# A change to a kernel

A Trainium2 kernel in raw Bass. Each change is traced through the code before it is run; then its result is given, and at the end why.

## The inputs

From the reference program:

~~~python
D_MODEL = 1024
BATCH = 1
SEQ = 512
DEPTH = 2
ATT_WIDTH = D_MODEL // 2
ATT_HEADS = 8
HEAD_DIM = ATT_WIDTH // ATT_HEADS
Q_BLOCK = 128
GMLP_WIDTH = D_MODEL // 4
GMLP_GROUPS = 4
GMLP_GROUP_DIM = GMLP_WIDTH // GMLP_GROUPS
CHUNK = 128
CONV_WIDTH = D_MODEL // 4
CONV_GROUPS = 4
CONV_K = 3
MIX_WIDTH = ATT_WIDTH + GMLP_WIDTH + CONV_WIDTH
SPLIT_SIZES = (ATT_WIDTH, ATT_WIDTH, ATT_WIDTH, ATT_HEADS,
               GMLP_WIDTH, GMLP_WIDTH,
               CONV_WIDTH, CONV_WIDTH, CONV_WIDTH)
IN_COLS = sum(SPLIT_SIZES)
PEER_HEADS = 8
N_KEYS = 128
N_EXPERTS = N_KEYS * N_KEYS
PEER_TOPK = 16
D_KEY = 256
D_HALF = D_KEY // 2
PEER_CHUNK = 128
EPS = 1e-6
kernel_name = "hybrid_fox_gmlp_conv_peer"
_drawn_inputs = setup_inputs
def setup_inputs(seed: int = 0) -> dict:
    key = jax.random.key(seed)
    ks = jax.random.split(key, 16)
    f32 = jnp.float32
    nrm = lambda k, shp: jax.random.normal(k, shp, dtype=f32)
    return {
        "x": nrm(ks[0], (BATCH, SEQ, D_MODEL)),
        "norm1_g": 1.0 + 0.05 * nrm(ks[1], (DEPTH, D_MODEL)),
        "w_in": nrm(ks[2], (DEPTH, D_MODEL, IN_COLS)) * D_MODEL ** -0.5,
        "b_forget": 3.0 + 0.5 * nrm(ks[3], (DEPTH, ATT_HEADS)),
        "sgu_norm_g": 1.0 + 0.05 * nrm(ks[4], (DEPTH, GMLP_WIDTH)),
        "w_spatial": nrm(ks[5], (DEPTH, GMLP_GROUPS, CHUNK, CHUNK)) * CHUNK ** -0.5,
        "b_spatial": 1.0 + 0.1 * nrm(ks[6], (DEPTH, GMLP_GROUPS, CHUNK)),
        "conv_w": nrm(ks[7], (DEPTH, CONV_K, CONV_WIDTH)) * CONV_K ** -0.5,
        "mix_norm_g": 1.0 + 0.05 * nrm(ks[8], (DEPTH, MIX_WIDTH)),
        "w_out": nrm(ks[9], (DEPTH, MIX_WIDTH, D_MODEL)) * MIX_WIDTH ** -0.5,
        "norm2_g": 1.0 + 0.05 * nrm(ks[10], (DEPTH, D_MODEL)),
        "w_query": nrm(ks[11], (DEPTH, D_MODEL, PEER_HEADS * D_KEY)) * D_MODEL ** -0.5,
        "sub_keys": nrm(ks[12], (DEPTH, 2, N_KEYS, D_HALF)) * D_HALF ** -0.5,
        "expert_u": nrm(ks[13], (DEPTH, N_EXPERTS, D_MODEL)) * D_MODEL ** -0.5,
        "expert_v": nrm(ks[14], (DEPTH, N_EXPERTS, D_MODEL)) * PEER_HEADS ** -0.5,
        "final_g": 1.0 + 0.05 * nrm(ks[15], (D_MODEL,)),
    }
def setup_inputs(seed=0):
    import zlib
    import numpy as np
    out = dict(_drawn_inputs(seed))
    spreads = {}
    factors = {}
    for name, (base, spread) in spreads.items():
        noise = np.random.default_rng([zlib.crc32(name.encode()), seed]).standard_normal(out[name].shape)
        drawn = base * np.exp(spread * noise) if base else spread * noise
        out[name] = __import__('jax').numpy.asarray(drawn.astype(out[name].dtype))
    for name, factor in factors.items():
        out[name] = (out[name] * factor).astype(out[name].dtype)
    return out
~~~

## The kernel

This version passes the check below. Parts that the changes do not touch are left out, as marked.

~~~python
from contextlib import ExitStack
import concourse.bass as bass
from concourse import mybir
ALU = mybir.AluOpType
ACT = mybir.ActivationFunctionType
AX = mybir.AxisListType
F32 = mybir.dt.float32
BF16 = mybir.dt.bfloat16
U32 = mybir.dt.uint32
P = 128
EPS = 1e-6
NEG = -3.0e38
MASKED = -1e30
SLAB = 512
NSLAB = 3
RING = 6
T_LAG, V_LAG, O_LAG, AT_LAG = 2, 3, 4, 5
DEEP = 3
NBUF = 8
GROUP = 2
BODY = 8
PARTS = 8
EARLY = 6
def trunk_kernel(nc, x_d, norm1_g, w_in, b_forget, sgu_g, w_spatial, b_spatial, conv_w, mix_g, w_out,
                 norm2_g, w_query, sub_keys, uv, final_g, out_d):
    L = norm1_g.shape[0]
    T, D = x_d.shape
    TILES = T // P
    DC = D // P
    H = b_forget.shape[1]
    AW = D // 2
    DH = AW // H
    GW = sgu_g.shape[1]
    GG = w_spatial.shape[2]
    GD = GW // GG
    CW = conv_w.shape[3] * P
    CC = CW // P
    AC = AW // P
    GC = GW // P
    KEYS = sub_keys.shape[3]
    NE = uv.shape[0] // L
    PH = w_query.shape[3] // 2 // P
    UNITS = 2 * PH
    K = 16
    SLOTS = PH * K
    HC = PH // 2
    CS = HC * K
    SCALE = float(DH) ** -0.5
    NQ = UNITS // (SLAB // P)
    LOOP = SLOTS // PARTS // BODY
    O_Q, O_K, O_V = 0, AW, 2 * AW
    O_F = 3 * AW
    O_G = O_F + H
    O_C = O_G + 2 * GW
    N_IN = 6
    N_OUT = D // SLAB
    SLABS = N_IN + N_OUT + NQ + 1
    S_F, S_C, S_G, S_V, S_Q, S_K, S_O = 0, 1, 2, 3, 4, 5, 6
    S_QY = S_O + N_OUT
    UN = TILES * H
    order = [("T1", i, f) for i in range(TILES) for f in range(2)]
# ... lines 62 to 68 left out
        order += [("P", s - T_LAG)] if T_LAG <= s < UN + T_LAG else []
        order += [("AT", (s - AT_LAG) // H)] if s >= AT_LAG and (s - AT_LAG) % H == H - 1 else []
    order += [(n, f, i) for f in range(N_OUT) for i in range(TILES) for n in ("OA", "OG", "OC")]
    order += [("T2", i, f) for i in range(TILES) for f in range(2)]
    for c in range(NQ):
        order += [("QA", c)] + ([("SA", c - 1)] if c else [])
    order += [("QB", 0), ("SA", NQ - 1)]
    for c in range(1, EARLY):
        order += [("QB", c), ("SB", c - 1)]
    order += [("SB", EARLY - 1)]
    def late(q):
        return range(EARLY + 2 * q, min(EARLY + 2 * q + 2, UNITS)) if q >= 0 else ()
    for q in range(PARTS):
        order += [("SB", c) for c in late(q - 2)] + [("QB", c) for c in late(q)]
    assert not late(PARTS - 3)
    place = {key: n for n, key in enumerate(order)}
    PER = len(order)
    def turn(l, *key):
        return l * PER + place[key]
    ctx = ExitStack()
    with ctx:
        def sb(name, shape, dt=F32):
            return ctx.enter_context(nc.sbuf_tensor(name, shape, dt))
        def sem(name):
            return ctx.enter_context(nc.semaphore(name))
        banks = [ctx.enter_context(nc.psum_tensor(f"bank{n}", [P, 512], F32)) for n in range(8)]
        x = sb("x", [P, TILES, D])
        h_nat = sb("h_nat", [P, TILES, D])
        wide = sb("wide", [P, TILES, DC, P])
        arena = sb("arena", [P, NBUF, 2 * D])
        slabs = [sb(f"slab{n}", [P, DC * SLAB]) for n in range(NSLAB)]
        scores = sb("scores", [P, TILES, UNITS, KEYS])
# ... lines 101 to 114 left out
        eidx = sb("eidx", [P, 2, SLOTS], U32)
# ... lines 116 to 122 left out
        flat = arena[:].rearrange("p a b -> p (a b)")
        def cut(region, at, shape):
            n = 1
            for s in shape:
                n *= s
            v = region[:, at:at + n]
            if len(shape) == 2:
                v = v.rearrange("p (a b) -> p a b", a=shape[0])
            return v, at + n
        at = 0
        qT, at = cut(flat, at, [AC, T])
        kT, at = cut(flat, at, [AC, T])
        v_nat, at = cut(flat, at, [TILES, AW])
        negF, at = cut(flat, at, [H, T])
        mixT, at = cut(flat, at, [DC, T])
        ug, at = cut(flat, at, [TILES, 2 * GW])
        TB = T - P
        qyA, _ = cut(gain[:], 0, [2, SLAB])
        sflat = scores[:].rearrange("p a b c -> p (a b c)")
        at = 0
        logit, at = cut(sflat, at, [DEEP, T])
        prob, at = cut(sflat, at, [DEEP, T])
        probT, at = cut(sflat, at, [2, T])
        o_att, at = cut(sflat, at, [2, AW])
        at = 0
        zpad, at = cut(sflat, at, [CC, T + 2])
        y_cv, at = cut(sflat, at, [CC, T])
        c_c, at = cut(sflat, at, [CC, T])
        vn, at = cut(sflat, at, [TILES, GW])
        zf, at = cut(sflat, at, [4, T])
        sgu_b, at = cut(sflat, at, [GW])
        wsp, at = cut(sflat, at, [GG, P])
        assert at <= TILES * UNITS * KEYS, at
        wflat = wide[:].rearrange("p a b c -> p (a b c)")
        qyB = [cut(region, n * TB, [TB])[0] for region in (gain[:], wflat) for n in range(2)]
        class Scratch:
            def __init__(self, region, at):
                self.cand, at = cut(region, at, [K * K])
                self.vals, at = cut(region, at, [2 * HC, K])
                kidx, at = cut(region, at, [2 * HC, K])
                self.top, at = cut(region, at, [HC, K])
                tidx, at = cut(region, at, [HC, K])
                tsel, at = cut(region, at, [CS])
                self.tself, at = cut(region, at, [CS])
                self.epart, at = cut(region, at, [2, CS])
                self.onehot, at = cut(region, max(at, UNITS // 2 * KEYS), [CS * K])
                assert at <= region.shape[1]
                self.kidx, self.tidx, self.tsel = kidx.bitcast(U32), tidx.bitcast(U32), tsel.bitcast(U32)
        first_scratch, later_scratch = Scratch(flat, 2 * AC * T), Scratch(sflat, 0)
        def scratch(t, c):
            return later_scratch if t or c else first_scratch
        def chunk_no(l, t, c):
            return 2 * (l * TILES + t) + c
        junk = wflat[:, 0:D]
        ss, ms, rstd = stat[:, 0:4], stat[:, 4:8], stat[:, 8:12]
        ssm = stat[:, 12:24]
        rm = stat[:, 24:36]
        rmax, nmax = stat[:, 84:87], stat[:, 87:90]
        rsum, rinv = stat[:, 90:93], stat[:, 93:96]
        gs, gr = stat[:, 44:60], stat[:, 60:76]
        dn = stat[:, 76:84]
        s_const = sem("const_loaded")
        s_layer = sem("layer_const_loaded")
        s_gain = sem("gain_loaded")
# ... lines 187 to 189 left out
        free = [sem(f"bank{n}_free") for n in range(RING)]
        s_vec = sem("vector_step")
        s_act = sem("scalar_step")
        s_sq = sem("square_summed")
        s_ms = sem("mean_square_ready")
        s_rms = sem("inverse_rms_ready")
        s_h = sem("h_ready")
# ... lines 197 to 207 left out
        s_oh = sem("head_out_ready")
        s_x = sem("x_mixed")
        s_sc = sem("exp_scores_ready")
        s_idx = sem("routing_ready")
        s_gexp = sem("gate_logits_ready")
        s_stage = sem("index_staged")
        s_land = [sem(f"slot_landed{n}") for n in range(NBUF)]
# ... lines 215 to 223 left out
        def wait_full(eng, l, *key):
            n = turn(l, *key)
            eng.wait_ge(full[n % RING], n // RING + 1)
            return banks[n % RING]
        def wait_free(eng, l, *key):
            n = turn(l, *key)
            if n >= RING:
                eng.wait_ge(free[n % RING], n // RING)
            return banks[n % RING]
        def is_full(ins, l, *key):
            ins.then_inc(full[turn(l, *key) % RING], 1)
        def is_free(ins, l, *key):
            ins.then_inc(free[turn(l, *key) % RING], 1)
        last_turn = [("CC", CC - 1), ("CB", CC - 1), ("G", TILES - 1), ("V", TILES - 1), ("Q", AC - 1), ("K", AC - 1)]
        last_turn += [("OC", f, TILES - 1) for f in range(N_OUT)]
        last_turn += [("QA", 0)] + [("QB", (f + 1) * (SLAB // P) - 1) for f in range(NQ)]
        rms_of_layer = [rstd, gr, rm, rstd]
        RMS = len(rms_of_layer)
        def acc_banks(t):
            return banks[6:8] if t % 2 == 0 else banks[4:6]
        def slab_no(l, s):
            return l * SLABS + s
        def slab_view(l, s, cols=SLAB):
            return slabs[slab_no(l, s) % NSLAB][:, 0:DC * cols].rearrange("p (c n) -> p c n", c=DC)
        def wait_slab(eng, l, s):
            n = slab_no(l, s)
            loads = sum(2 if m % SLABS == 0 else 1 for m in range(n % NSLAB, n + 1, NSLAB))
            eng.wait_ge(s_slab[n % NSLAB], 16 * loads)
        block = ctx.enter_context(nc.Block())
        @block.sync
        def _(sp):
            sp.dma_start(x[:], x_d.rearrange("(i p) d -> p i d", p=P)).then_inc(s_const, 16)
            for l in range(L):
                def parameters():
                    if l:
                        sp.wait_ge(s_xe, l * TILES)
                    sp.dma_start(gain[:], norm1_g[l:l + 1, :].broadcast_to([P, D])).then_inc(s_gain, 16)
                    sp.dma_start(sgu_b[:], sgu_g[l:l + 1, :].broadcast_to([P, GW])).then_inc(s_layer, 16)
                    sp.dma_start(wsp[:], w_spatial[l]).then_inc(s_layer, 16)
                    sp.dma_start(bsp[:], b_spatial[l]).then_inc(s_layer, 16)
                    sp.dma_start(mixg[:], mix_g[l]).then_inc(s_layer, 16)
                    sp.dma_start(cw[:], conv_w[l]).then_inc(s_layer, 16)
                    sp.dma_start(bf[:], b_forget[l].unsqueeze(1)).then_inc(s_layer, 16)
                    sp.dma_start(keysT[:], sub_keys[l]).then_inc(s_layer, 16)
# ... lines 268 to 302 left out
        def _(pool):
# ... lines 304 to 317 left out
            def inverse_roots(n, dst):
                pool.wait_ge(s_ms, n + 1)
                nc.gpsimd.tensor_tensor(dst, dst, neghalf[:, 0:dst.shape[1]], ALU.pow).then_inc(s_rms, 1)
            def gather_chunk(n0, t, c0):
                with pool.Fori(0, CS // BODY) as it:
                    for b in range(BODY):
                        j = b % NBUF
                        pool.wait_ge(s_used, it * BODY + (n0 + b + 1))
                        pool.nop(nofuse=True)
                        nc.gpsimd.tensor_copy(stage[:, j:j + 1],
                                              eidx[:, t % 2, bass.ds(it * BODY + (c0 + b), 1)])\
                          .then_inc(s_stage, 1)
                        pool.wait_ge(s_stage, it * BODY + (n0 + b + 1))
                        pool.nop(nofuse=True)
                        nc.gpsimd.indirect_dma_start(
                            arena[:, j, :], None, uv,
                            bass.IndirectOffsetOnAxis(ap=stage[:, j:j + 1], axis=0)).then_inc(s_land[j], 16)
            for l in range(L):
# ... lines 336 to 339 left out
                    inverse_roots(l * RMS + k, dst)
                for t in range(TILES):
                    n0 = (l * TILES + t) * SLOTS
                    for c in range(2):
                        pool.wait_ge(s_idx, chunk_no(l, t, c) + 1)
                        gather_chunk(n0 + c * CS, t, c * CS)
            inverse_roots(L * RMS, rstd)
        @block.scalar
        def _(act):
            steps = [0]
            def step(ins):
                steps[0] += 1
                ins.then_inc(s_act, 1)
                act.wait_ge(s_act, steps[0])
            def copy_out(dst, l, *key, scale=1.0):
                b = wait_full(act, l, *key)
                n = 1
                for s in dst.shape[1:]:
                    n *= s
                is_free(nc.scalar.activation(dst, b[0:dst.shape[0], 0:n].rearrange("p (a b) -> p a b", a=dst.shape[1])
                                             if len(dst.shape) == 3 else b[0:dst.shape[0], 0:n],
                                             ACT.Copy, scale=scale), l, *key)
            squared = [0]
            def square(src, total):
                if squared[0]:
                    act.wait_ge(s_sq, squared[0])
                squared[0] += 1
                nc.scalar.activation(junk[:, 0:src.shape[1]], src, ACT.Square, accum_out=total).then_inc(s_sq, 1)
            act.wait_ge(s_const, 16)
            for l in range(L):
# ... lines 370 to 393 left out
                for i in range(TILES):
                    act.wait_ge(s_og, l * TILES + i + 1)
                    square(ug[:, i, 0:GW], ssm[:, 4 + i:5 + i])
                for s in range(UN + O_LAG):
                    if s < UN:
                        d, W = s % DEEP, (s // H + 1) * P
                        act.wait_ge(s_nmax, l * UN + s + 1)
                        nc.scalar.activation(prob[:, d, 0:W], logit[:, d, 0:W], ACT.Exp, bias=nmax[:, d:d + 1],
                                             accum_out=rsum[:, d:d + 1]).then_inc(s_exp, 1)
# ... lines 403 to 405 left out
                    if s >= O_LAG and (s - O_LAG) % H == H - 1:
                        act.wait_ge(s_oh, l * UN + s - O_LAG + 1)
                        i = (s - O_LAG) // H
                        square(o_att[:, i % 2, :], ssm[:, i:i + 1])
                for i in range(TILES):
                    act.wait_ge(s_x, l * TILES + i + 1)
                    square(x[:, i, :], ss[:, i:i + 1])
                for i in range(TILES):
                    copy_out(wide[:, i, 0:DC // 2, :], l, "T2", i, 0)
                def gate_exp(t, c):
                    act.wait_ge(s_gexp, chunk_no(l, t, c) + 1)
                    top = scratch(t, c).top
                    nc.scalar.activation(top, top, ACT.Exp).then_inc(s_sc, 1)
                for c in range(NQ):
                    copy_out(qyA[:, c % 2, :], l, "QA", c)
                    if c >= 3:
                        copy_out(scores[:, 0, 4 * c - 4:4 * c, :], l, "SA", c - 1)
                copy_out(qyB[0], l, "QB", 0)
                copy_out(scores[:, 0, UNITS - 4:UNITS, :], l, "SA", NQ - 1)
                for c in range(1, EARLY):
                    copy_out(qyB[c % 4], l, "QB", c)
                    copy_out(scores[:, 1:TILES, c - 1, :], l, "SB", c - 1)
                copy_out(scores[:, 1:TILES, EARLY - 1, :], l, "SB", EARLY - 1)
                gate_exp(0, 0)
                for t in range(TILES):
                    for q in range(PARTS):
                        if t == 0:
                            for c in late(q - 1):
                                copy_out(qyB[c % 4], l, "QB", c)
                        if q == PARTS // 2 - 1:
                            gate_exp(t, 1)
                        if q == PARTS - 1 and t + 1 < TILES:
                            gate_exp(t + 1, 0)
                        if q % (PARTS // 2) == 0:
                            act.wait_ge(s_idx, chunk_no(l, t, q // (PARTS // 2)) + 1)
                        c0 = q * LOOP * BODY
                        n0 = (l * TILES + t) * SLOTS + c0
                        with act.Fori(0, LOOP) as it:
                            nc.scalar.activation(gstage[:], gate[:, t % 2, bass.ds(it * BODY + c0, BODY)], ACT.Copy)
                            for b in range(0, BODY, GROUP):
                                group = slice(b, b + GROUP)
                                done = n0 + b + GROUP
                                act.wait_ge(s_dot, it * BODY + done)
                                nc.scalar.activation(gelu[:, group], dots[:, group], ACT.Gelu_apprx_tanh)\
                                  .then_inc(s_ge, GROUP)
                                act.wait_ge(s_ge, it * BODY + done)
                                for k in range(b, b + GROUP):
                                    nc.scalar.activation(wts[:, k:k + 1], gelu[:, k:k + 1], ACT.Copy,
                                                         scale=gstage[:, k:k + 1]).then_inc(s_w, 1)
                                act.wait_ge(s_w, it * BODY + done)
                                for k in range(b, b + GROUP):
                                    act.wait_ge(s_used, it * BODY + (n0 + k + 1))
                                    nc.scalar.activation(diag[:, k % NBUF, :], ident[:], ACT.Copy,
                                                         scale=wts[:, k:k + 1]).then_inc(s_dg, 1)
            for i in range(TILES):
                act.wait_ge(s_xe, (L - 1) * TILES + i + 1)
                square(x[:, i, :], ss[:, i:i + 1])
        @block.vector
        def _(dve):
            V = nc.vector
            steps = [0]
            squares = [0]
            def step(ins):
                steps[0] += 1
                ins.then_inc(s_vec, 1)
                dve.wait_ge(s_vec, steps[0])
            def copy_out(dst, l, *key):
                b = wait_full(dve, l, *key)
                n = 1
                for s in dst.shape[1:]:
                    n *= s
                src = b[:, 0:n].rearrange("p (a b) -> p a b", a=dst.shape[1]) if len(dst.shape) == 3 else b[:, 0:n]
                is_free(V.tensor_copy(dst, src), l, *key)
            roots = [0]
            def mean_square(dst, src, width):
                return V.tensor_scalar(dst, src, 1.0 / width, EPS, ALU.mult, ALU.add)
            def wait_roots(ins):
                ins.then_inc(s_ms, 1)
                roots[0] += 1
                dve.wait_ge(s_rms, roots[0])
            def norm_scales():
                squares[0] += TILES
                dve.wait_ge(s_sq, squares[0])
                wait_roots(mean_square(rstd, ss, D))
            def norm(i):
                return V.scalar_tensor_tensor(out=h_nat[:, i, :], in0=x[:, i, :], scalar=rstd[:, i:i + 1],
                                              in1=gain[:], op0=ALU.mult, op1=ALU.mult)
            def topk_head(l, t, h):
                w, k = scratch(t, h // HC), h % HC
                if t < 2:
                    for key in (("SA", 2 * h // 4),) if t == 0 else (("SB", 2 * h), ("SB", 2 * h + 1)):
                        n = turn(l, *key)
                        dve.wait_ge(free[n % RING], n // RING + 1)
                for half in range(2):
                    s, v, n = scores[:, t, 2 * h + half, :], w.vals[:, 2 * k + half, :], w.kidx[:, 2 * k + half, :]
                    step(V.max(v[:, 0:8], s))
                    V.max_index(n[:, 0:8], v[:, 0:8], s)
                    step(V.match_replace(s, v[:, 0:8], s, NEG))
                    step(V.max(v[:, 8:16], s))
                    step(V.max_index(n[:, 8:16], v[:, 8:16], s))
                s, v, n = w.cand, w.top[:, k, :], w.tidx[:, k, :]
                step(V.tensor_tensor(s.rearrange("p (a b) -> p a b", a=K),
                                     w.vals[:, 2 * k, :].unsqueeze(2).broadcast_to([P, K, K]),
                                     w.vals[:, 2 * k + 1, :].unsqueeze(1).broadcast_to([P, K, K]), ALU.add))
                step(V.max(v[:, 0:8], s))
                V.max_index(n[:, 0:8], v[:, 0:8], s)
                step(V.match_replace(s, v[:, 0:8], s, NEG))
                step(V.max(v[:, 8:16], s))
                step(V.max_index(n[:, 8:16], v[:, 8:16], s))
            def expert_numbers(l, t, c):
                w = scratch(t, c)
                step(V.tensor_copy(dn[:, 0:HC], w.top[:, :, 0]))
                V.tensor_tensor(w.top, w.top, dn[:, 0:HC].unsqueeze(2).broadcast_to([P, HC, K]),
                                ALU.subtract).then_inc(s_gexp, 1)
                places = w.tidx.rearrange("p h k -> p (h k)")
                oh = w.onehot.rearrange("p (a b) -> p a b", b=K)
                oh4 = w.onehot.rearrange("p (h a b) -> p h a b", h=HC, b=K)
                for half in range(2):
                    if half == 0:
                        step(V.tensor_scalar(w.tsel, places, 4, None, ALU.logical_shift_right))
                    else:
                        step(V.tensor_scalar(w.tsel, places, 15, None, ALU.bitwise_and))
                    V.tensor_copy(w.tself, w.tsel)
                    ep = w.epart[:, half, :]
                    ep3 = ep.rearrange("p (h k) -> p h k", h=HC)
                    step(V.tensor_copy(ep3, w.kidx.rearrange("p (h f) k -> p h f k", f=2)[:, :, half, :]))
                    step(V.tensor_tensor(oh, iota[:].unsqueeze(1).broadcast_to([P, CS, K]),
                                         w.tself.unsqueeze(2).broadcast_to([P, CS, K]), ALU.is_equal))
                    step(V.tensor_tensor(oh4, oh4, ep3.unsqueeze(2).broadcast_to([P, HC, K, K]), ALU.mult))
                    step(V.tensor_reduce(ep, oh, AX.X, ALU.add))
                step(V.scalar_tensor_tensor(out=w.epart[:, 0, :], in0=w.epart[:, 0, :], scalar=float(KEYS),
                                            in1=w.epart[:, 1, :], op0=ALU.mult, op1=ALU.add))
                step(V.tensor_scalar(w.epart[:, 0, :], w.epart[:, 0, :], float(l * NE), None, ALU.add))
                step(V.tensor_copy(eidx[:, t % 2, c * CS:(c + 1) * CS], w.epart[:, 0, :]))
            def gates(l, t, c):
                w = scratch(t, c)
                dve.wait_ge(s_sc, chunk_no(l, t, c) + 1)
                step(V.tensor_reduce(dn[:, 0:HC], w.top, AX.X, ALU.add))
                step(V.reciprocal(dn[:, 0:HC], dn[:, 0:HC]))
                V.tensor_tensor(gate[:, t % 2, c * CS:(c + 1) * CS].rearrange("p (h k) -> p h k", h=HC), w.top,
                                dn[:, 0:HC].unsqueeze(2).broadcast_to([P, HC, K]), ALU.mult).then_inc(s_idx, 1)
            def routing_part(l, t, q):
                t, c = (t, 1) if q < PARTS // 2 else (t + 1, 0)
                if t < TILES:
                    for k in ((0,), (1,), (2, 3), ())[q % 4]:
                        topk_head(l, t, c * HC + k)
                    if q % 4 == 3:
                        expert_numbers(l, t, c)
                        gates(l, t, c)
            def add_experts(l, t):
                dve.wait_ge(s_acc, l * TILES + t + 1)
                for f in range(2):
                    xs = x[:, t, f * 512:(f + 1) * 512]
                    ins = V.tensor_tensor(xs, acc_banks(t)[f][:], xs, ALU.add)
                ins.then_inc(s_xe, 1)
            dve.wait_ge(s_const, 16)
            for l in range(L):
                dve.wait_ge(s_gain, 16 * (2 * l + 1))
                dve.wait_ge(s_layer, 16 * 7 * (l + 1))
                norm_scales()
                for i in range(TILES):
                    norm(i).then_inc(s_h, 1)
                    if i:
                        copy_out(wide[:, i - 1, DC // 2:DC, :], l, "T1", i - 1, 1)
# ... lines 570 to 635 left out
                is_free(V.tensor_copy(ssm[:, 8:8 + TILES], b[:, 0:TILES]), l, "CS")
# ... lines 637 to 645 left out
                for s in range(UN + AT_LAG):
                    if s < UN:
# ... lines 648 to 654 left out
                        n = turn(l, "S", s)
                        dve.wait_ge(free[n % RING], n // RING + 1)
                        V.tensor_scalar(nmax[:, d:d + 1], rmax[:, d:d + 1], -1.0, None, ALU.mult).then_inc(s_nmax, 1)
                    if O_LAG <= s < UN + O_LAG:
                        w = s - O_LAG
                        i, h = w // H, w % H
                        dve.wait_ge(s_pv, l * UN + w + 1)
                        if w >= 2 * H and h == 0:
                            dve.wait_ge(s_sq, squares[0] + TILES + (i - 2) + 1)
                        V.tensor_scalar(o_att[:, i % 2, h * DH:(h + 1) * DH], banks[6 + w % 2][:, 0:DH],
                                        rinv[:, w % DEEP:w % DEEP + 1], None, ALU.mult).then_inc(s_oh, 1)
                    if T_LAG <= s < UN + T_LAG:
                        w = s - T_LAG
# ... lines 668 to 673 left out
                                                b[:].rearrange("p (c n) -> p c n", c=AC),
                                                mixg[:, 0:AC].unsqueeze(2).broadcast_to([P, AC, P]), ALU.mult),
                                l, "AT", i)
                squares[0] += 2 * TILES
                dve.wait_ge(s_sq, squares[0])
                n = turn(l, "CS")
                dve.wait_ge(free[n % RING], n // RING + 1)
                step(mean_square(rm[:, 0:4], ssm[:, 0:4], AW))
                step(mean_square(rm[:, 4:8], ssm[:, 4:8], GW))
                wait_roots(mean_square(rm[:, 8:12], ssm[:, 8:12], CW))
                for f in range(N_OUT):
                    for i in range(TILES):
                        xs = x[:, i, f * SLAB:(f + 1) * SLAB]
                        for k, key in enumerate(("OA", "OG", "OC")):
# ... lines 688 to 691 left out
                            n = turn(l, key, f, i)
                            dve.wait_ge(free[n % RING], n // RING + 1)
                        if f == N_OUT - 1:
                            dve.nop().then_inc(s_x, 1)
                dve.wait_ge(s_gain, 16 * (2 * l + 2))
                norm_scales()
                for i in range(TILES):
                    norm(i).then_inc(s_h, 1)
                    if i:
                        copy_out(wide[:, i - 1, DC // 2:DC, :], l, "T2", i - 1, 1)
                copy_out(wide[:, TILES - 1, DC // 2:DC, :], l, "T2", TILES - 1, 1)
                for c in range(2):
                    copy_out(scores[:, 0, 4 * c:4 * c + 4, :], l, "SA", c)
                    for k in ((0,), (1, 2, 3))[c]:
                        topk_head(l, 0, k)
                expert_numbers(l, 0, 0)
                gates(l, 0, 0)
                for t in range(TILES):
                    for q in range(PARTS):
                        n0 = (l * TILES + t) * SLOTS + q * LOOP * BODY
                        if t == 0:
                            for c in late(q - 3):
                                copy_out(scores[:, 1:TILES, c, :], l, "SB", c)
                        routing_part(l, t, q)
                        with dve.Fori(0, LOOP) as it:
# ... lines 717 to 726 left out
                dve.wait_ge(s_xe, (l + 1) * TILES)
            dve.wait_ge(s_gain, 16 * (2 * L + 1))
            norm_scales()
            for i in range(TILES):
                norm(i).then_inc(s_out, 1)
        @block.tensor
        def _(pe):
            def mm(out, lhsT, rhs, start, stop):
                return nc.tensor.matmul(out, lhsT, rhs, start=start, stop=stop)
            def transposes(l, i, name, f):
                b = wait_free(pe, l, name, i, f)
                for c in range(DC // 2):
                    col = (f * (DC // 2) + c) * P
                    ins = nc.tensor.transpose(b[:, c * P:(c + 1) * P], h_nat[:, i, col:col + P], ident[:])
                is_full(ins, l, name, i, f)
            def feature_major(l, s, cols, c0, m, *key):
                b = wait_free(pe, l, *key)
                w = slab_view(l, s, cols)
                for c in range(DC):
                    ins = mm(b[0:m, :], w[:, c, c0:c0 + m], wide[:, :, c, :], c == 0, c == DC - 1)
                is_full(ins, l, *key)
            def token_major(l, s, i, *key):
                b = wait_free(pe, l, *key)
                w = slab_view(l, s)
                for c in range(DC):
                    ins = mm(b[:], wide[:, i, c, :], w[:, c, :], c == 0, c == DC - 1)
                is_full(ins, l, *key)
            def zeros(bank, opens):
                for c in range(4):
                    ins = mm(bank[:, c * P:(c + 1) * P], ident16[:], zero16[:], opens and c == 0,
                             not opens and c == 3)
                return ins
            def in_sbuf(l, *key):
                n = turn(l, *key)
                pe.wait_ge(free[n % RING], n // RING + 1)
            pe.wait_ge(s_setup, 9)
            pe.nop().then_inc(s_used, NBUF)
            for l in range(L):
# ... lines 765 to 818 left out
                for s in range(UN + AT_LAG):
                    if s < UN:
                        i, h = s // H, s % H
                        W = (i + 1) * P
# ... lines 823 to 861 left out
                            for c in range(lo, hi):
                                ins = mm(b[:], mixT[:, c, i * P:(i + 1) * P], w[:, c, :], c == lo, c == hi - 1)
                            is_full(ins, l, key, f, i)
                for i in range(TILES):
                    pe.wait_ge(s_h, (2 * l + 1) * TILES + i + 1)
                    for f in range(2):
                        transposes(l, i, "T2", f)
                for i in range(TILES):
                    for f in range(2):
                        in_sbuf(l, "T2", i, f)
                per = SLAB // P
                def first_queries(c):
                    wait_slab(pe, l, S_QY + c)
                    b = wait_free(pe, l, "QA", c)
                    w = slab_view(l, S_QY + c)
                    for u in range(per):
                        for k in range(DC):
                            ins = mm(b[:, u * P:(u + 1) * P], w[:, k, u * P:(u + 1) * P], wide[:, 0, k, :],
                                     k == 0, k == DC - 1)
                    is_full(ins, l, "QA", c)
                def first_scores(c):
                    in_sbuf(l, "QA", c)
                    b = wait_free(pe, l, "SA", c)
                    for u in range(per):
                        ins = mm(b[:, u * KEYS:(u + 1) * KEYS], qyA[:, c % 2, u * P:(u + 1) * P], keysT[:, u % 2, :],
                                 True, True)
                    is_full(ins, l, "SA", c)
                def unit_queries(c):
                    s = S_QY + 1 + c // per
                    if c % per == 0:
                        wait_slab(pe, l, s)
                    b = wait_free(pe, l, "QB", c)
                    w = slab_view(l, s)
                    for k in range(DC):
                        ins = mm(b[:, 0:TB], w[:, k, (c % per) * P:(c % per + 1) * P], wide[:, 1:TILES, k, :],
                                 k == 0, k == DC - 1)
                    is_full(ins, l, "QB", c)
                def unit_scores(c):
                    in_sbuf(l, "QB", c)
                    b = wait_free(pe, l, "SB", c)
                    for i in range(TILES - 1):
                        ins = mm(b[:, i * KEYS:(i + 1) * KEYS], qyB[c % 4][:, i * P:(i + 1) * P], keysT[:, c % 2, :],
                                 True, True)
                    is_full(ins, l, "SB", c)
                for c in range(NQ):
                    first_queries(c)
                    if c:
                        first_scores(c - 1)
                unit_queries(0)
                first_scores(NQ - 1)
                for c in range(1, EARLY):
# ... lines 913 to 915 left out
                for t in range(TILES):
# ... lines 917 to 923 left out
                        zeros(acc[f], True)
                    for q in range(PARTS):
                        if t == 0:
                            for c in late(q - 2):
                                unit_scores(c)
                            for c in late(q):
                                unit_queries(c)
                        n0 = (l * TILES + t) * SLOTS + q * LOOP * BODY
                        with pe.Fori(0, LOOP) as it:
                            for b in range(BODY):
                                j = b % NBUF
# ... lines 935 to 943 left out
def kernel(x, norm1_g, w_in, b_forget, sgu_norm_g, w_spatial, b_spatial, conv_w, mix_norm_g, w_out,
# ... lines 945 to 948 left out
    def chunked(w):
        l, d, n = w.shape
        return w.reshape(l, d // P, P, n).transpose(0, 2, 1, 3)
    L, D = norm1_g.shape
# ... lines 953 to 971 left out
    for name, a in arrays.items():
        a = np.ascontiguousarray(a)
        fed[f"in_{name}"] = a
        args.append(nc.dram_tensor(f"in_{name}", a.shape, mybir.dt.from_np(a.dtype), kind="ExternalInput").ap())
    out = nc.dram_tensor("out_0", arrays["x"].shape, F32, kind="ExternalOutput").ap()
# ... lines 977 to 980 left out
~~~

## The check

Each version is built for the chip and then run in the instruction-level simulator with its race detector on. The run must end, and the outputs must be finite and agree with the reference within bounds. A version can fail by a data race, a semaphore race, a deadlock, NaN or inf, wrong values, a read of memory that it has not written, or a refusal by the build. The simulator fills memory that was never written with NaN and refuses most reads of bytes that still belong to an earlier tile. The race detector takes semaphore waits and drains, with what follows from them, as order. Queue order serves between TensorE's matmuls and transposes, except in the row-tile case below; on another engine it does not order a compute instruction's write after an earlier compute instruction's read, whatever the distance. It also counts as data races, when nothing orders them, two engines on one PSUM bank and 32-partition quadrant, reads included; two matmuls from different row tiles of one tiling mode into one bank and quadrant; and two Pool instructions in which different Q7 cores both read or both write the same 16 partitions, the cores being counted from each operand's start partition. A wait on an engine's compute instruction covers its earlier compute instructions. Most reads of SBUF or PSUM bytes last written under another tensor's name are refused, padding included.

## Change 1, to the kernel above

~~~diff
--- before.py
+++ after.py
@@ -20,7 +20,7 @@
 GROUP = 2
 BODY = 8
 PARTS = 8
-EARLY = 6
+EARLY = 4
 def trunk_kernel(nc, x_d, norm1_g, w_in, b_forget, sgu_g, w_spatial, b_spatial, conv_w, mix_g, w_out,
                  norm2_g, w_query, sub_keys, uv, final_g, out_d):
     L = norm1_g.shape[0]
@@ -43,7 +43,9 @@
     UNITS = 2 * PH
     K = 16
     SLOTS = PH * K
-    HC = PH // 2
+    HC = 2
+    CHUNKS = PH // HC
+    PC = PARTS // CHUNKS
     CS = HC * K
     SCALE = float(DH) ** -0.5
     NQ = UNITS // (SLAB // P)
@@ -69,18 +71,20 @@
         order += [("P", s - T_LAG)] if T_LAG <= s < UN + T_LAG else []
         order += [("AT", (s - AT_LAG) // H)] if s >= AT_LAG and (s - AT_LAG) % H == H - 1 else []
     order += [(n, f, i) for f in range(N_OUT) for i in range(TILES) for n in ("OA", "OG", "OC")]
-    order += [("T2", i, f) for i in range(TILES) for f in range(2)]
-    for c in range(NQ):
-        order += [("QA", c)] + ([("SA", c - 1)] if c else [])
+    order += [("T2", i, f) for i in range(2) for f in range(2)] + [("QA", 0)]
+    order += [("T2", i, f) for i in range(2, TILES) for f in range(2)] + [("SA", 0), ("QA", 1)]
+    for c in range(2, NQ):
+        order += [("QA", c), ("SA", c - 1)]
     order += [("QB", 0), ("SA", NQ - 1)]
     for c in range(1, EARLY):
         order += [("QB", c), ("SB", c - 1)]
     order += [("SB", EARLY - 1)]
     def late(q):
-        return range(EARLY + 2 * q, min(EARLY + 2 * q + 2, UNITS)) if q >= 0 else ()
+        first = EARLY + 2 * (q - 1)
+        return range(first, min(first + 2, UNITS)) if q >= 1 else ()
     for q in range(PARTS):
-        order += [("SB", c) for c in late(q - 2)] + [("QB", c) for c in late(q)]
-    assert not late(PARTS - 3)
+        order += [("QB", c) for c in late(q)] + [("SB", c) for c in late(q - 1)]
+    assert not late(PARTS - 1)
     place = {key: n for n, key in enumerate(order)}
     PER = len(order)
     def turn(l, *key):
@@ -156,23 +160,30 @@
         wflat = wide[:].rearrange("p a b c -> p (a b c)")
         qyB = [cut(region, n * TB, [TB])[0] for region in (gain[:], wflat) for n in range(2)]
         class Scratch:
-            def __init__(self, region, at):
-                self.cand, at = cut(region, at, [K * K])
+            def __init__(self, small, cand, onehot):
+                region, at = small
                 self.vals, at = cut(region, at, [2 * HC, K])
                 kidx, at = cut(region, at, [2 * HC, K])
                 self.top, at = cut(region, at, [HC, K])
                 tidx, at = cut(region, at, [HC, K])
                 tsel, at = cut(region, at, [CS])
                 self.tself, at = cut(region, at, [CS])
-                self.epart, at = cut(region, at, [2, CS])
-                self.onehot, at = cut(region, max(at, UNITS // 2 * KEYS), [CS * K])
-                assert at <= region.shape[1]
+                self.epart, self.end = cut(region, at, [2, CS])
+                self.cand, _ = cut(*cand, [K * K])
+                self.onehot, _ = cut(*onehot, [CS * K])
                 self.kidx, self.tidx, self.tsel = kidx.bitcast(U32), tidx.bitcast(U32), tsel.bitcast(U32)
-        first_scratch, later_scratch = Scratch(flat, 2 * AC * T), Scratch(sflat, 0)
+        free_at = 2 * AC * T
+        first_scratch = Scratch((flat, free_at), (flat, free_at + 512), (flat, free_at + 1024))
+        later_scratch = Scratch((sflat, 0), (wflat, 2 * TB), (sflat, 2 * HC * KEYS))
+        assert first_scratch.end <= free_at + 512 and later_scratch.end <= 2 * HC * KEYS
+        assert CS * K <= 2 * HC * KEYS and 2 * TB + K * K <= D
         def scratch(t, c):
             return later_scratch if t or c else first_scratch
+        def next_chunk(t, q):
+            c = q // PC + 1
+            return (t, c) if c < CHUNKS else (t + 1, 0)
         def chunk_no(l, t, c):
-            return 2 * (l * TILES + t) + c
+            return CHUNKS * (l * TILES + t) + c
         junk = wflat[:, 0:D]
         ss, ms, rstd = stat[:, 0:4], stat[:, 4:8], stat[:, 8:12]
         ssm = stat[:, 12:24]
@@ -208,7 +219,8 @@
         s_oh = sem("head_out_ready")
         s_x = sem("x_mixed")
         s_sc = sem("exp_scores_ready")
-        s_idx = sem("routing_ready")
+        s_idx = sem("expert_numbers_ready")
+        s_gates = sem("gates_ready")
         s_gexp = sem("gate_logits_ready")
         s_stage = sem("index_staged")
         s_land = [sem(f"slot_landed{n}") for n in range(NBUF)]
@@ -237,7 +249,7 @@
         last_turn = [("CC", CC - 1), ("CB", CC - 1), ("G", TILES - 1), ("V", TILES - 1), ("Q", AC - 1), ("K", AC - 1)]
         last_turn += [("OC", f, TILES - 1) for f in range(N_OUT)]
         last_turn += [("QA", 0)] + [("QB", (f + 1) * (SLAB // P) - 1) for f in range(NQ)]
-        rms_of_layer = [rstd, gr, rm, rstd]
+        rms_of_layer = [rstd, gr, rm] + [rstd[:, i:i + 1] for i in range(TILES)]
         RMS = len(rms_of_layer)
         def acc_banks(t):
             return banks[6:8] if t % 2 == 0 else banks[4:6]
@@ -340,7 +352,7 @@
                     inverse_roots(l * RMS + k, dst)
                 for t in range(TILES):
                     n0 = (l * TILES + t) * SLOTS
-                    for c in range(2):
+                    for c in range(CHUNKS):
                         pool.wait_ge(s_idx, chunk_no(l, t, c) + 1)
                         gather_chunk(n0 + c * CS, t, c * CS)
             inverse_roots(L * RMS, rstd)
@@ -410,34 +422,38 @@
                 for i in range(TILES):
                     act.wait_ge(s_x, l * TILES + i + 1)
                     square(x[:, i, :], ss[:, i:i + 1])
-                for i in range(TILES):
-                    copy_out(wide[:, i, 0:DC // 2, :], l, "T2", i, 0)
                 def gate_exp(t, c):
                     act.wait_ge(s_gexp, chunk_no(l, t, c) + 1)
                     top = scratch(t, c).top
                     nc.scalar.activation(top, top, ACT.Exp).then_inc(s_sc, 1)
-                for c in range(NQ):
+                act.wait_ge(s_sq, squared[0])
+                for i in range(2):
+                    copy_out(wide[:, i, 0:DC // 2, :], l, "T2", i, 0)
+                act.wait_ge(s_h, (2 * l + 2) * TILES)
+                copy_out(qyA[:, 0, :], l, "QA", 0)
+                for i in range(2, TILES):
+                    copy_out(wide[:, i, 0:DC // 2, :], l, "T2", i, 0)
+                for c in range(1, NQ):
                     copy_out(qyA[:, c % 2, :], l, "QA", c)
-                    if c >= 3:
+                    if c >= 2:
                         copy_out(scores[:, 0, 4 * c - 4:4 * c, :], l, "SA", c - 1)
+                    if c == 2:
+                        gate_exp(0, 0)
                 copy_out(qyB[0], l, "QB", 0)
                 copy_out(scores[:, 0, UNITS - 4:UNITS, :], l, "SA", NQ - 1)
                 for c in range(1, EARLY):
                     copy_out(qyB[c % 4], l, "QB", c)
                     copy_out(scores[:, 1:TILES, c - 1, :], l, "SB", c - 1)
                 copy_out(scores[:, 1:TILES, EARLY - 1, :], l, "SB", EARLY - 1)
-                gate_exp(0, 0)
                 for t in range(TILES):
                     for q in range(PARTS):
                         if t == 0:
                             for c in late(q - 1):
                                 copy_out(qyB[c % 4], l, "QB", c)
-                        if q == PARTS // 2 - 1:
-                            gate_exp(t, 1)
-                        if q == PARTS - 1 and t + 1 < TILES:
-                            gate_exp(t + 1, 0)
-                        if q % (PARTS // 2) == 0:
-                            act.wait_ge(s_idx, chunk_no(l, t, q // (PARTS // 2)) + 1)
+                        if q % PC == PC - 1 and chunk_no(0, t, q // PC) + 1 < CHUNKS * TILES:
+                            gate_exp(*next_chunk(t, q))
+                        if q % PC == 0:
+                            act.wait_ge(s_gates, chunk_no(l, t, q // PC) + 1)
                         c0 = q * LOOP * BODY
                         n0 = (l * TILES + t) * SLOTS + c0
                         with act.Fori(0, LOOP) as it:
@@ -536,20 +552,21 @@
                 step(V.scalar_tensor_tensor(out=w.epart[:, 0, :], in0=w.epart[:, 0, :], scalar=float(KEYS),
                                             in1=w.epart[:, 1, :], op0=ALU.mult, op1=ALU.add))
                 step(V.tensor_scalar(w.epart[:, 0, :], w.epart[:, 0, :], float(l * NE), None, ALU.add))
-                step(V.tensor_copy(eidx[:, t % 2, c * CS:(c + 1) * CS], w.epart[:, 0, :]))
+                V.tensor_copy(eidx[:, t % 2, c * CS:(c + 1) * CS], w.epart[:, 0, :]).then_inc(s_idx, 1)
+                dve.wait_ge(s_idx, chunk_no(l, t, c) + 1)
             def gates(l, t, c):
                 w = scratch(t, c)
                 dve.wait_ge(s_sc, chunk_no(l, t, c) + 1)
                 step(V.tensor_reduce(dn[:, 0:HC], w.top, AX.X, ALU.add))
                 step(V.reciprocal(dn[:, 0:HC], dn[:, 0:HC]))
                 V.tensor_tensor(gate[:, t % 2, c * CS:(c + 1) * CS].rearrange("p (h k) -> p h k", h=HC), w.top,
-                                dn[:, 0:HC].unsqueeze(2).broadcast_to([P, HC, K]), ALU.mult).then_inc(s_idx, 1)
+                                dn[:, 0:HC].unsqueeze(2).broadcast_to([P, HC, K]), ALU.mult).then_inc(s_gates, 1)
             def routing_part(l, t, q):
-                t, c = (t, 1) if q < PARTS // 2 else (t + 1, 0)
+                t, c = next_chunk(t, q)
                 if t < TILES:
-                    for k in ((0,), (1,), (2, 3), ())[q % 4]:
+                    for k in range(q % PC * HC // PC, (q % PC + 1) * HC // PC):
                         topk_head(l, t, c * HC + k)
-                    if q % 4 == 3:
+                    if q % PC == PC - 1:
                         expert_numbers(l, t, c)
                         gates(l, t, c)
             def add_experts(l, t):
@@ -674,6 +691,15 @@
                                                 b[:].rearrange("p (c n) -> p c n", c=AC),
                                                 mixg[:, 0:AC].unsqueeze(2).broadcast_to([P, AC, P]), ALU.mult),
                                 l, "AT", i)
+                def mean_square_2(i):
+                    dve.wait_ge(s_sq, squares[0] + i + 1)
+                    mean_square(rstd[:, i:i + 1], ss[:, i:i + 1], D).then_inc(s_ms, 1)
+                def norm_2(i):
+                    if i == 0:
+                        dve.wait_ge(s_gain, 16 * (2 * l + 2))
+                    roots[0] += 1
+                    dve.wait_ge(s_rms, roots[0])
+                    norm(i).then_inc(s_h, 1)
                 squares[0] += 2 * TILES
                 dve.wait_ge(s_sq, squares[0])
                 n = turn(l, "CS")
@@ -693,24 +719,29 @@
                             dve.wait_ge(free[n % RING], n // RING + 1)
                         if f == N_OUT - 1:
                             dve.nop().then_inc(s_x, 1)
-                dve.wait_ge(s_gain, 16 * (2 * l + 2))
-                norm_scales()
-                for i in range(TILES):
-                    norm(i).then_inc(s_h, 1)
-                    if i:
-                        copy_out(wide[:, i - 1, DC // 2:DC, :], l, "T2", i - 1, 1)
-                copy_out(wide[:, TILES - 1, DC // 2:DC, :], l, "T2", TILES - 1, 1)
-                for c in range(2):
-                    copy_out(scores[:, 0, 4 * c:4 * c + 4, :], l, "SA", c)
-                    for k in ((0,), (1, 2, 3))[c]:
-                        topk_head(l, 0, k)
+                            if i >= 2:
+                                norm_2(i - 2)
+                            if i >= 1:
+                                mean_square_2(i - 1)
+                norm_2(TILES - 2)
+                mean_square_2(TILES - 1)
+                copy_out(wide[:, 0, DC // 2:DC, :], l, "T2", 0, 1)
+                norm_2(TILES - 1)
+                for i in range(1, TILES):
+                    copy_out(wide[:, i, DC // 2:DC, :], l, "T2", i, 1)
+                copy_out(scores[:, 0, 0:4, :], l, "SA", 0)
+                for k in range(HC):
+                    topk_head(l, 0, k)
                 expert_numbers(l, 0, 0)
                 gates(l, 0, 0)
+                n = turn(l, "SA", NQ - 1)
+                dve.wait_ge(free[n % RING], n // RING + 1)
+                squares[0] += TILES
                 for t in range(TILES):
                     for q in range(PARTS):
                         n0 = (l * TILES + t) * SLOTS + q * LOOP * BODY
-                        if t == 0:
-                            for c in late(q - 3):
+                        if t * PARTS + q <= PARTS:
+                            for c in late(t * PARTS + q - 2):
                                 copy_out(scores[:, 1:TILES, c, :], l, "SB", c)
                         routing_part(l, t, q)
                         with dve.Fori(0, LOOP) as it:
@@ -862,13 +893,10 @@
                             for c in range(lo, hi):
                                 ins = mm(b[:], mixT[:, c, i * P:(i + 1) * P], w[:, c, :], c == lo, c == hi - 1)
                             is_full(ins, l, key, f, i)
-                for i in range(TILES):
+                def activations(i):
                     pe.wait_ge(s_h, (2 * l + 1) * TILES + i + 1)
                     for f in range(2):
                         transposes(l, i, "T2", f)
-                for i in range(TILES):
-                    for f in range(2):
-                        in_sbuf(l, "T2", i, f)
                 per = SLAB // P
                 def first_queries(c):
                     wait_slab(pe, l, S_QY + c)
@@ -903,10 +931,21 @@
                         ins = mm(b[:, i * KEYS:(i + 1) * KEYS], qyB[c % 4][:, i * P:(i + 1) * P], keysT[:, c % 2, :],
                                  True, True)
                     is_full(ins, l, "SB", c)
-                for c in range(NQ):
+                for i in range(2):
+                    activations(i)
+                for f in range(2):
+                    in_sbuf(l, "T2", 0, f)
+                first_queries(0)
+                for i in range(2, TILES):
+                    activations(i)
+                first_scores(0)
+                first_queries(1)
+                for c in range(2, NQ):
                     first_queries(c)
-                    if c:
-                        first_scores(c - 1)
+                    first_scores(c - 1)
+                for i in range(1, TILES):
+                    for f in range(2):
+                        in_sbuf(l, "T2", i, f)
                 unit_queries(0)
                 first_scores(NQ - 1)
                 for c in range(1, EARLY):
@@ -924,10 +963,10 @@
                         zeros(acc[f], True)
                     for q in range(PARTS):
                         if t == 0:
-                            for c in late(q - 2):
-                                unit_scores(c)
                             for c in late(q):
                                 unit_queries(c)
+                            for c in late(q - 1):
+                                unit_scores(c)
                         n0 = (l * TILES + t) * SLOTS + q * LOOP * BODY
                         with pe.Fori(0, LOOP) as it:
                             for b in range(BODY):
~~~

### Trace

1. The diff in order.
 - EARLY goes from 6 to 4.
 - HC goes from 4 to 2, so CHUNKS = 4, PC = 2 and CS = 32.
 - `order` interleaves T2, QA and SA, and `late` is shifted.
 - `Scratch` is split into small, cand and onehot pieces over `flat`, `wflat` and `sflat`.
 - `s_idx` now means expert numbers; the new `s_gates` means gates.
 - `rms_of_layer` gets four single columns of `rstd`.
 - Pool loops over four chunks.
 - ACT reorders its T2/QA/SA copies, moves `gate_exp(0, 0)` and waits on `s_gates`.
 - DVE pipelines norm 2 into the mix loop, and `routing_part` is regrouped.
 - PE reorders activations, queries and scores.

2. Does the PE issue order equal `order`? PE runs T2(0), T2(1), QA0, T2(2), T2(3), SA0, QA1, QA2, SA1, QA3, SA2, QB0, SA3. `order` gives the same list. In the PARTS loop both put QB before SB. The numbering agrees.

3. Can the ring of six banks lock? Offsets are T2(0,0)=0 to T2(1,1)=3, QA0=4, T2(2,0)=5 to T2(3,1)=8, SA0=9, QA1=10, QA2=11, SA1=12, QA3=13, SA2=14, QB0=15, SA3=16.
 - T2(2,1) needs offset 0 freed, by ACT. T2(3,0) needs offset 1, which DVE frees before `norm_2(TILES - 1)`.
 - SA0 needs offset 3, DVE's copy of tile 1. QA1 needs QA0, freed by ACT after `act.wait_ge(s_h, (2 * l + 2) * TILES)`.
 - That wait needs `norm_2(3)`, which on DVE follows only the T2(0,1) copy.
 - QB0 needs SA0, freed by DVE's copy.
 - ACT's `gate_exp(0, 0)` stands after SA1. It needs DVE's two heads, which read SA0 alone (`2 * h // 4` = 0 for h = 0, 1).
 No cycle appears in these printed lines.

4. Is norm 2 ordered per tile? `mean_square_2(i)` waits `squares[0] + i + 1` on `s_sq`. ACT's square of tile i follows `s_x`. Pool answers `s_ms` in sequence, seven per layer, and `norm_2` waits the next `s_rms`. The last call, `inverse_roots(L * RMS, rstd)`, matches with RMS = 7. The SP load of gain 2 is left out (lines 268 to 302), so its wait cannot be checked.

5. Is `junk` clear before `wide[:, 0]` is filled? ACT waits `act.wait_ge(s_sq, squared[0])`. DVE passed `mean_square_2(TILES - 1)`, hence the fourth square, before `copy_out(wide[:, 0, ...` . For `qyA`, which lies over `gain`, the `s_h` wait closes the read by the norms. QA2's write to `qyA[:, 0, :]` follows QA2's full signal, which covers SA0, issued earlier on PE.

6. Does the later scratch hit live data?
 - Small takes 64+64+32+32+32+32+64 = 320 words of `sflat`, inside units 0 to 3 of tile 0, already searched by chunk 0.
 - Onehot takes 512 to 1023, units 4 to 7, used after chunk 1's heads.
 - Cand takes `wflat` 768 to 1023, inside `wide[:, 0]`. Its last reader is QA3, and `dve.wait_ge(free[n % RING], n // RING + 1)` for SA3 comes after it on PE. `qyB` ends at 768.

7. Where does the first scratch lie? `free_at = 2 * AC * T` = 2·4·512 = 4096 words of `flat`. Small is 4096 to 4415: vals 4096 to 4159, kidx 4160 to 4223, top 4224 to 4255. Cand is 4608 to 4863, onehot 5120 to 5631. `flat` is `arena` of [P, 8, 2·1024], so slot 2 is words 4096 to 6143. The whole first scratch is slot 2, a gather target.

8. What kept gathers out of slot 2 while `top` was live? In the old code `s_idx` was incremented by the last multiply of `gates`, after the final read of `w.top`. Now `expert_numbers` ends with `V.tensor_copy(eidx[...], ...).then_inc(s_idx, 1)`, and `gates` follows with `dve.wait_ge(s_sc, ...)`, `V.tensor_reduce(dn[:, 0:HC], w.top, ...)`, the reciprocal and the multiply that reads `w.top`. The protection that came with the old increment has left.

9. Run by hand at l = 0, t = 0, c = 0. DVE subtracts the maximum in `top` and increments `s_gexp` to 1. ACT's Exp in place on `top` may begin. DVE continues with the onehot steps and copies eidx; `s_idx` = 1.
 - Pool passes `pool.wait_ge(s_idx, 1)` and enters `gather_chunk(0, 0, 0)`.
 - Trip 0, b = 2, j = 2: `pool.wait_ge(s_used, 3)`. PE's `pe.nop().then_inc(s_used, NBUF)` made `s_used` 8 at setup, so this holds at once.
 - `s_stage` reaches 3 by Pool's own copy. The indirect DMA then writes `arena[:, 2, :]`, words 4096 to 6143, over `top`.
 - DVE at that moment is at the `s_sc` wait or in `gates`, reading words 4224 to 4255.

10. Does some other line order that DMA after `gates`? The waits in Pool's path are `s_idx` >= 1, `s_used` >= 3 and `s_stage` >= 3. None is raised by `gates` (its increment is `s_gates`, waited by ACT only) or by ACT's Exp (`s_sc`, waited by DVE only). Lines 336 to 339 of Pool precede the gathers and end in the norm roots; a wait there on layer 0's gates would have to be unseen, while the only `s_gates` waiter introduced by the diff is ACT. `s_used`'s first eight units are released before any routing. Nor does DVE wait for `s_land[2]` before `gates`.

11. Could the two first gathers hide it by time? Slots 0 and 1 are issued first and `gates` is short, so values may well survive. The Trainium skill's DMA page makes a completion semaphore the ordering a kernel author has between one DMA and the next, and for a DMA write against compute accesses, as here, the detector counts only waits and drains, with what follows from them. Elapsed time is not order. Both the ACT Exp (read and write of `top`) and DVE's reads are unordered with the DMA write.

12. Are chunk 1 and later the same? `later_scratch` has its small and onehot pieces in `scores` and cand in `wide`, not in `arena`. Their `top` is therefore outside the gather targets and the early `s_idx` is harmless there. For eidx, DVE's own `dve.wait_ge(s_idx, ...)` replaces the step. `gate` is now protected for ACT by `s_gates`.

13. Weighing: the early `s_idx` leaves the first gather into slot 2 unordered with Exp and `gates` on `first_scratch.top`, in layer 0 already and on every schedule as far as semaphores go. The interleaving of T2, QA and SA appears sound. A data race on the arena is forecast, with wrong gates as a possible consequence rather than the first report.

Verdict before the run: it fails with a data race (chance of passing: 4 in 100).

### Result

The version failed with a data race.

~~~text
RaceCondition: Single-core race (core 0)
WRITE(arena) without proper synchronization with prior op READ(arena) which is DVE instruction #330, but this WRITE is only synchronized with DVE instructions through #327. The current op is SDMA packets on SWDGE queue 0 (qPoolDynamic) engines 0,1,2,3,4,5,6,7,8,9,10,11,12,13,14,15 (#2 on engine 0).
Prior Instruction I-10456 : DVE TensorTensor wait:S[vector_step]>=95 out=[dt.float32@gate_set:[[256, 128], [1, 32]]] in=[dt.float32@arena_set+4224:[[16384, 128], [1, 32]], dt.float32@stat_set+76:[[96, 128], [1, 2], [0, 16]]] op=AluOpType.mult  update:S[gates_ready]++1
Current Instruction I-218 :  PL DMACopy out=[dt.float32@arena_set+4096:[[16384, 128], [1, 2048]]] in=[dt.float32@in_uv_set:[[2048, 32768], [1, 2048]], dt.uint32@stage_set+2:[[8, 128], [1, 1]], R[Pool_last_index_216]] queue=qPoolDynamic mode=Copy oob_is_err=True cce_op=AluOpType.bypass single_packet=False ant_dge_precooked=False  update:S[slot_landed2]+=16
~~~

## Trying a fix

Steps 7 to 10 found it: the gather into `arena+4096` (`slot_landed2`) is unordered with the DVE multiply reading `top` at `arena+4224`, #330, beyond the synchronized #327. `top` needs storage outside gather slots; delaying Pool until `s_gates` would undo the early `s_idx` for that chunk.

~~~diff
--- before.py
+++ after.py
@@ -174,7 +174,9 @@
                 self.kidx, self.tidx, self.tsel = kidx.bitcast(U32), tidx.bitcast(U32), tsel.bitcast(U32)
         free_at = 2 * AC * T
-        first_scratch = Scratch((flat, free_at), (flat, free_at + 512), (flat, free_at + 1024))
+        tail = TILES * UNITS * KEYS - 10 * CS
+        assert at <= tail and (TILES - 1) * UNITS * KEYS + EARLY * KEYS <= tail
+        first_scratch = Scratch((sflat, tail), (flat, free_at + 512), (flat, free_at + 1024))
         later_scratch = Scratch((sflat, 0), (wflat, 2 * TB), (sflat, 2 * HC * KEYS))
-        assert first_scratch.end <= free_at + 512 and later_scratch.end <= 2 * HC * KEYS
+        assert first_scratch.end <= TILES * UNITS * KEYS and later_scratch.end <= 2 * HC * KEYS
         assert CS * K <= 2 * HC * KEYS and 2 * TB + K * K <= D
         def scratch(t, c):
~~~

The small piece takes words 7872 to 8191 of `scores`, past the printed cuts of `sflat`, which end at 6916, and past ACT's early units. DVE overwrites it only with late scores, after `gates` and many waited steps. `cand`, `onehot` and the index reads finish before `s_idx`, so the arena is clear then. A left-out user of that tail, or a second fault in the changed bank order, remains the main risk; a pass is likelier. Chance of passing: 83 in 100.

The patched version passed the check.

The run confirms that the moved words remove the race; the patched version was not run on a chip. The patch cures the fault, keeps the early `s_idx` for all chunks, and gives up only the tail of `scores` as spare space. The forecast's "overwrites it only with late scores" is too narrow: `match_replace` on tile 3's units 13 to 15 and the next layer's first chunk write there too, both after `gates`. The left-out lines remain unseen.

## Why change 1 failed

The deciding rule, from the message and the Trainium skill's architecture page, is that engines synchronize only through semaphores: an increment on a compute instruction orders that instruction and the compute instructions before it on its engine, not the reads that follow. Before the change the last multiply of `gates` raised `s_idx`, so one increment covered both the expert numbers and the last read of `w.top`.

A chip is exposed too: the gather may overwrite `top` before the gates are formed; whether it lands in time is not run.

The trace in hindsight. The forecast of the trace was right, and by the real cause. Steps 7 to 10 decided it: the placement of `top` in slot 2, the moved `s_idx`, and the Pool waits at 1, 3 and 3. Step 4 left open a gain load in unprinted lines, and step 10 the unprinted Pool lines; the failing run settles the latter, since no wait there ordered the DMA after #330. Step 11's remark that values may well survive is a guess, not run. The Exp pair it also names is not in the message, but the moved `top` removes it as well. The trace named no separate second fault, and the patched version passed without showing one.

To carry over. When a change raises a "ready" semaphore earlier, list every read and write that the old increment covered and the new one does not. Then check whether what it releases overwrites bytes from those reads, or reads or overwrites bytes from those writes, with no other wait between; overlaid buffers count.
